# A change to a kernel

A Trainium2 kernel in raw Bass. Each change is traced through the code before it is run; then its result is given, and at the end why.

## The inputs

From the reference program:

~~~python
D_MODEL = 1024
BATCH = 1
SEQ = 256
DEPTH = 2
N_BRANCH = 4
BRANCH_WIDTH = 256
Q_BLOCK = 128
EPS = 1e-6
NEG_BIG = -1e30
DSA_HEADS = 4
DSA_HEAD_DIM = 64
DSA_Q_LATENT = 128
DSA_KV_LATENT = 128
IDX_HEADS = 8
IDX_DIM = 32
TOPK_MAX = 256
RWKV_HEADS = 4
RWKV_HEAD_DIM = 64
RWKV_LORA_W = 64
RWKV_LORA_A = 64
RWKV_LORA_G = 128
RWKV_GN_EPS = 64e-5
MLSTM_HEADS = 4
MLSTM_QK_DIM = 32
MLSTM_V_DIM = 64
MLSTM_CHUNK = 64
CONV_WIDTH = 4
GATE_SOFTCAP = 15.0
FOX_HEADS = 4
FOX_HEAD_DIM = 64
D_FF_DENSE = 2816
N_EXPERTS = 8
TOP_K_EXPERTS = 2
D_FF_EXPERT = 3584
N_DENSE_LAYERS = (DEPTH + 1) // 2
N_MOE_LAYERS = DEPTH // 2
DSA_SPLITS = (DSA_Q_LATENT, DSA_KV_LATENT, IDX_DIM, IDX_HEADS)
RWKV_WIDTH = RWKV_HEADS * RWKV_HEAD_DIM
RWKV_SPLITS = (RWKV_WIDTH, RWKV_WIDTH, RWKV_WIDTH, RWKV_LORA_W, RWKV_LORA_A, RWKV_LORA_G)
FOX_SPLITS = (FOX_HEADS * FOX_HEAD_DIM,) * 3 + (FOX_HEADS,)
GATE_SPLITS = (D_MODEL,) * N_BRANCH
D_IN = sum(GROUP_SPLITS)
~~~

The reference program's inputs, by name, type and shape:

~~~text
x: float32 [1, 256, 1024]
norm_mix_g: float32 [2, 1024]
w_in: float32 [2, 1024, 6964]
dsa_g_cq: float32 [2, 128]
dsa_g_ckv: float32 [2, 128]
dsa_g_kidx: float32 [2, 32]
dsa_w_uq: float32 [2, 128, 4, 128]
dsa_w_qidx: float32 [2, 128, 8, 32]
dsa_w_uv: float32 [2, 4, 128, 64]
rwkv_mu: float32 [2, 1024]
rwkv_w0: float32 [2, 256]
rwkv_w_up: float32 [2, 64, 256]
rwkv_a0: float32 [2, 256]
rwkv_a_up: float32 [2, 64, 256]
rwkv_g_up: float32 [2, 128, 256]
rwkv_k_k: float32 [2, 256]
rwkv_k_a: float32 [2, 256]
rwkv_r_k: float32 [2, 4, 64]
rwkv_ln_g: float32 [2, 256]
rwkv_ln_b: float32 [2, 256]
mlstm_conv_w: float32 [2, 4, 256]
mlstm_conv_b: float32 [2, 256]
mlstm_b_i: float32 [2, 4]
mlstm_b_f: float32 [2, 4]
mlstm_norm_g: float32 [2, 256]
fox_b_f: float32 [2, 4]
w_branch: float32 [2, 4, 256, 1024]
w_out: float32 [2, 1024, 1024]
norm_ffn_g: float32 [2, 1024]
ffn_w1: float32 [1, 1024, 2816]
ffn_w3: float32 [1, 1024, 2816]
ffn_w2: float32 [1, 2816, 1024]
moe_router: float32 [1, 1024, 8]
moe_w1: float32 [1, 8, 1024, 3584]
moe_w3: float32 [1, 8, 1024, 3584]
moe_w2: float32 [1, 8, 3584, 1024]
final_norm_g: float32 [1024]
~~~

## The kernel

This version passes the check below. Parts that the changes do not touch are left out, as marked.

~~~python
import numpy as np
import concourse.bass as bass
import concourse.mybir as mybir
F32 = mybir.dt.float32
F32R = mybir.dt.float32r
ALU = mybir.AluOpType
ACT = mybir.ActivationFunctionType
AX = mybir.AxisListType
P = 128
D = 1024
T = 256
TT = T // P
# ... lines 13 to 34 left out
for _b, _n in enumerate(BRANCH_ORDER):
    for _h in range(2):
        GROUPS[f"gate{_b}{_h}"] = [(Z_GATE + _n * D + _h * 512, 512, 0)]
# ... lines 38 to 46 left out
def _episodes():
    eps, alt = [], 0
    own = {
        "ds_tr": [("dT", 4), ("dTk", 5)],
        "ds_q": [("dQ0", 6), ("dQ1", 7), ("dQi", 4)],
        "ds_dot0": [("dD0_%d" % b, 4 + b) for b in range(4)],
        "ds_dot1": [("dD1_%d" % b, 4 + b) for b in range(4)],
        "ml_D": [("mD0", 4), ("mD1", 5), ("mD2", 6)],
        "ml_qk": [("mQ%d" % h, 4 + h) for h in range(4)],
        "fx_L": [("fL%d" % i, 4 + i) for i in range(4)],
        "fx_T": [("fT%d" % i, 4 + i) for i in range(3)],
        "fx_O": [("fO", 7)],
        "ml_T": [("mT%d" % i, 4 + i) for i in range(3)],
        "ml_N": [("mN", 7)],
        "ml_Y": [("mY", 4)],
        "ds_L": [("dL%d" % i, 4 + i) for i in range(4)],
        "ds_T": [("dP%d" % i, 4 + i) for i in range(3)],
        "ds_O": [("dO0", 7), ("dO1", 4)],
        "ds_Y": [("dY", 5)],
        "rw_lora": [("rKK", 7), ("rW", 4), ("rA", 5), ("rG", 6)],
        "rw_tr": [("rtV", 4), ("rtA", 5), ("rtB", 6), ("rtK", 7), ("rBon", 4)],
        "rw_prod": [("rLT%d" % h, 4 + (1 + h) % 4) for h in range(4)] + [("rKT%d" % h, 4 + (1 + h) % 4) for h in range(4)],
        "rw_x0": [("rX0_0", 4), ("rX0_1", 5)],
        "rw_app": [("rLkV", 4), ("rXA0", 5), ("rXA1", 6)],
        "rw_state": [("rRp", 7), ("rP0", 4), ("rP1", 5), ("rG0", 6), ("rG1", 7), ("rS2", 4), ("rS3", 5)],
        "rw_Y": [("rY", 6)],
        "rw_gn": [("rMean", 7), ("rVar", 4)],
    }
    for j in range(1, 6):
        own["rw_m%d" % j] = [(f"rZ{j}_0", 4), (f"rZ{j}_1", 5), (f"rX{j}_0", 6), (f"rT{j}_0", 7), (f"rX{j}_1", 4), (f"rT{j}_1", 5)]
    own["rw_m5"] = [e for e in own["rw_m5"] if e[0][:2] != "rX"]
    for s in SCHEDULE:
        if s in ("norm_mix", "norm_ffn", "mrg_tr"):
            eps += [(f"{s}{b}", b) for b in range(4)]
        elif s in GROUPS or s.startswith("out"):
            eps += [(s + "a", alt), (s + "b", alt + 1)]
            alt = 2 - alt
        elif s.startswith("br"):
            for h in range(2):
                eps += [(f"{s}{h}a", alt), (f"{s}{h}b", alt + 1)]
                alt = 2 - alt
        else:
            eps += own.get(s, [])
    return eps
EPISODES = _episodes()
EP_BANK = dict(EPISODES)
EP_IN_BANK = [[n for n, b in EPISODES if b == k] for k in range(8)]
EP_NO = {n: EP_IN_BANK[b].index(n) for n, b in EPISODES}
PIECE = 2048
MIX_PIECES = sum(2 if (s in GROUPS or s.startswith("out")) else 1 if s.startswith("br") else 0 for s in SCHEDULE)
DENSE_BLOCKS = FF_DENSE // P
DENSE_GROUPS = -(-DENSE_BLOCKS // 4)
DENSE_PIECES = 4 * DENSE_GROUPS + DENSE_BLOCKS // 2
EXP_GROUPS = FF_EXPERT // 512
EXP_BLOCKS = FF_EXPERT // P
EXP_PIECES = 4 * EXP_GROUPS + EXP_BLOCKS // 2
# ... lines 103 to 112 stand in the diff
THIRDS = HOLD // 32
PLACE_HOLDS = [HOLD if wide else P // 2 for wide in WIDE]
PLACE_MOST = [min(T, 2 * T // max(r, 1)) for r in PLACE_RANK]
OVER_PLACE = list(range(EXPERTS)) + [p for p in range(EXPERTS) if PLACE_MOST[p] > PLACE_HOLDS[p] + HOLD]
OVER_FROM = PLACE_HOLDS + [PLACE_HOLDS[p] + HOLD for p in OVER_PLACE[EXPERTS:]]
# ... lines 118 to 131 stand in the diff
for _l in range(LAYERS):
    for _s in SCHEDULE:
        if _s in SPLIT_GROUPS:
            FIRST_OF[_l, _s] = len(HIGH_SLOT)
            HIGH_SLOT += [0, 1]
        elif _s.startswith("br"):
            FIRST_OF[_l, _s] = len(HIGH_SLOT)
            HIGH_SLOT += [None]
    if _l == 0:
        HIGH_SLOT += [n % HIGH_DENSE for n in range(DENSE_PIECES)]
for _h in HIGH_SLOT:
    SPLIT_NO.append((SPLIT_NO[-1] if SPLIT_NO else 0) + (_h is not None))
SPLIT_LATER = {"gate31": "mrg_tr"}
def next_split(l, s):
    i = SPLIT_GROUPS.index(s) + 1
    if i < len(SPLIT_GROUPS):
        return FIRST_OF[l, SPLIT_GROUPS[i]]
    return FIRST_DENSE if l == 0 else None
def _columns(spec):
    at, out = 0, {}
    for name, n in spec:
        out[name] = (at, n)
        at += n
    return out, at
CONST, N_CONST = _columns([("ident", 128), ("pair_ones", 128), ("pair_mean", 128), ("negtri", 128), ("masks", 256),
                           ("level", 768), ("ident64", 64), ("reset", 256), ("ones", 256), ("before", 128),
                           ("iota", 256), ("pick", 8), ("key", 8), ("place_rank", 8), ("holds", 8), ("over_from", OVERS), ("eps", 1), ("gn_eps", 1), ("one", 1), ("is_f", 1), ("is_i", 1)])
SMALL, N_SMALL = _columns([("w_uq", 512), ("w_qidx", 256), ("w_uv", 256), ("wa_up", 256), ("g_up", 256), ("router", 64),
                           ("g_mix", 8), ("g_ffn", 8), ("mu", 8), ("w0", 2), ("a0", 2), ("k_k", 2), ("k_a", 2), ("r_k", 2),
                           ("ln_g", 2), ("ln_b", 2), ("conv_w", 8), ("conv_b", 2), ("gate_b", 1)])
ROW, N_ROW = _columns([("g_cq", 128), ("g_ckv", 128), ("g_kidx", 32), ("ml_g", 256)])
def constants():
    c = np.zeros((P, N_CONST), np.float32)
    i, j = np.arange(P)[:, None], np.arange(P)[None, :]
    def put(name, value):
        at, n = CONST[name]
        c[:, at:at + n] = value
    put("ident", i == j)
    put("pair_ones", i // 64 == j // 64)
    put("pair_mean", (i // 64 == j // 64) / 64.0)
    put("negtri", np.where(j <= i, 0.0, NEG))
    chunk = i // 64 == j // 64
    put("masks", np.concatenate([(i < j) & chunk, (i <= j) & chunk], 1))
    put("level", np.concatenate([(i < j) & (i // 2 ** (n + 1) == j // 2 ** (n + 1)) & (i // 2 ** n != j // 2 ** n)
                                 for n in range(6)], 1))
    put("ident64", (i % 64) == np.arange(64)[None, :])
    put("reset", (np.arange(256) % 64 != 0)[None, :])
    put("ones", 1.0)
    put("before", i < j)
    put("iota", np.arange(256)[None, :])
    for h in range(4):
        c[[h, 32 + h], CONST["pick"][0] + h] = 1.0
        c[64 + h, CONST["pick"][0] + 4 + h] = 1.0
    put("key", np.where(np.arange(8) == 0, 1e6, -np.arange(8.0))[None, :])
    put("place_rank", np.array(PLACE_RANK, np.float32)[None, :])
    put("holds", np.array(PLACE_HOLDS, np.float32)[None, :])
    put("over_from", np.array(OVER_FROM, np.float32)[None, :])
    put("eps", EPS)
    put("gn_eps", GN_EPS)
    put("one", 1.0)
    put("is_f", i >= 32)
    put("is_i", i < 32)
    return c
def build(nc, x_in, stream, small_in, row_in, const_in, final_in, out):
    sems = {}
    def sem(name):
        if name not in sems:
            sems[name] = nc.alloc_semaphore(name)
        return sems[name]
    def sb(name, shape):
        return nc.alloc_sbuf_tensor(name, shape, F32)
    x = sb("resid", [P, TT, D])
    xn = sb("xn", [P, TT, D])
    small = sb("smalls", [P, N_SMALL])
    row = sb("rows", [P, N_ROW])
    stat = sb("stat", [P, 144])
    over_i = nc.alloc_sbuf_tensor("over_i", [P, 1], mybir.dt.int32)
    place_i = nc.alloc_sbuf_tensor("place_i", [P, EXPERTS + OVERS], mybir.dt.int32)
    slab_at = -(-nc.sbuf_base // 32) * 32
    SLAB = (nc.sbuf_top - slab_at) // 32 * 8
    nc.alloc_sbuf_tensor("slab", [P, SLAB], F32)
    placed = [0]
    def place(name, shape, dtype):
        n = int(np.prod(shape[1:]))
        t = nc.alloc_sbuf_tensor_at(name, shape, dtype, offset=slab_at + 4 * placed[0])
        placed[0] += -(-n // 8) * 8
        assert placed[0] <= SLAB, (name, placed[0], SLAB)
        return t
    def both(name, shape):
        at = placed[0]
        plain = place(name, shape, F32)
# ... lines 223 to 228 stand in the diff
    placed_hT = placed[0]
    hT_h = place("hT_h", [P, KC, T], F32R)
    hT_l = place("hT_l", [P, KC, T], F32R)
    arena_at = placed[0]
    ARENA = SLAB - arena_at
    arena, arena_r = both("arena", [P, ARENA])
    placed[0] = placed_hT
    hT = place("hT", [P, KC, T], F32)
    placed[0] = arena_at
    high_dense = place("high_dense", [P, HIGH_DENSE - HIGH_MIX, PIECE], F32R)
    denseT_h = place("denseT_h", [P, DENSE_BLOCKS, T], F32R)
# ... lines 240 to 265 stand in the diff
        at, n = CONST[name]
        return const_r[:, at:at + n].bitcast(F32) if name in ROUNDED else const[:, at:at + n]
    def exact(name):
        at, n = CONST[name]
        return const_r[:, at:at + n]
    def s_(l, name):
        at, n = SMALL[name]
        return small[:, at:at + n]
    def r_(l, name):
        at, n = ROW[name]
        return row[:, at:at + n]
    top = [0]
    def area(*shape):
        n = int(np.prod(shape))
        a = arena[:, top[0]:top[0] + n]
        top[0] += n
        assert top[0] <= ARENA, top[0]
        if len(shape) == 2:
            a = a.rearrange("p (a b) -> p a b", a=shape[0])
        if len(shape) == 3:
            a = a.rearrange("p (a b c) -> p a b c", a=shape[0], b=shape[1])
        if len(shape) == 4:
            a = a.rearrange("p (a b c d) -> p a b c d", a=shape[0], b=shape[1], c=shape[2])
        return a
    yT = area(4, 2, T)
    gates = area(2, TT, D)
    Zr = area(8, T + 1)
    shared = top[0]
    z_lat = area(TT, 512)
    z_mvo = area(TT, 512)
    z_idx = area(TT, 40)
    conv_in = area(2, T + 3)
    conv = area(2, T)
    conv_s = area(2, T)
    g_pre, g_tmp, g_exp, g_cum, g_pos, g_key = (area(T) for _ in range(6))
    g_pos_h, g_key_h, g_pos_l, g_key_l = (arena_r[:, top[0] - n * T:top[0] - n * T + T] for n in (6, 4, 2, 1))
    foxq, foxk = area(2, T), area(2, T)
    probs = area(TT, 4, T)
    probsT = area(12, P)
    relu = area(8, T)
    mlP = relu.rearrange("p a b -> p (a b)").rearrange("p (a b c) -> p a b c", a=TT, b=4)
    lat_n = area(TT, 2, P)
    lat_sq = area(TT, 2, P)
    ki4 = area(TT, 4, 32)
    ki_sq = area(TT, 32)
    latT = area(2, T)
    kiT = area(T)
    dsq = area(4, T)
    qiT = area(2, T)
    score_r = arena_r[:, top[0]:top[0] + TT * T].rearrange("p (a b) -> p a b", a=TT)
    score = area(TT, T)
    best = area(TT, 8)
    dsO = relu[:, 0:4, :]
    cell = area(TT, 256)
    cell_sq = lat_sq.rearrange("p a b c -> p a (b c)")
    osig = conv_s
# ... lines 322 to 350 left out
    yexp = area(D)
    rank = area(TT, EXPERTS + 1)
    took = area(TT, EXPERTS + 1)
    weight = area(TT, EXPERTS + 1)
    rtmp = area(TT, 64)
    over = area(8)
    of_expert = area(8, EXPERTS)
    of_place = area(8, EXPERTS + OVERS + 1)
    sits = area(EXPERTS, EXPERTS)
    placing = yexp[:, 0:512].rearrange("p (q a e) -> p q a e", q=8, a=EXPERTS)
    outranks = yexp[:, 512:512 + EXPERTS * EXPERTS].rearrange("p (a e) -> p a e", a=EXPERTS)
    key, ranked = over[:, 0:8], rtmp[:, 0, 0:8]
    assert top[0] <= ARENA - D
    final_g = arena[:, ARENA - D:ARENA]
    def bank2(name, n=T):
        return pb[EP_BANK[name]][:, :].rearrange("p (a b) -> p a b", a=512 // n)
    def bank(name):
        return pb[EP_BANK[name]]
    def full(eng, l, name):
        b = EP_BANK[name]
        eng.wait_ge(sem(f"bank{b}_full"), l * len(EP_IN_BANK[b]) + EP_NO[name] + 1)
    def drained(eng, l, name):
        b = EP_BANK[name]
        eng.wait_ge(sem(f"bank{b}_free"), l * len(EP_IN_BANK[b]) + EP_NO[name] + 1)
    def freed(name):
        return sem(f"bank{EP_BANK[name]}_free")
    def begin(eng, l, name):
        b = EP_BANK[name]
        before = l * len(EP_IN_BANK[b]) + EP_NO[name]
        if before:
            eng.wait_ge(sem(f"bank{b}_free"), before)
    def filled(name):
        return sem(f"bank{EP_BANK[name]}_full")
    HEADS = [(h, h // 2, slice(64 * (h % 2), 64 * (h % 2) + 64)) for h in range(4)]
    def tsl(tt):
        return slice(tt * P, tt * P + P)
    ctx_block = nc.Block()
    block = ctx_block.__enter__()
    @block.sync
    def _(sp):
        sp.dma_start(x[:, :, :], x_in.rearrange("b (t p) d -> p (b t) d", p=P)).then_inc(sem("x_in"), 16)
        sp.dma_start(const[:, :], const_in).then_inc(sem("const_in"), 16)
        def load(n, before, i=None, step=0):
            src = stream[n] if i is None else stream[bass.ds(i * step + n, 1)].rearrange("a p n -> (a p) n")
            if before is not None:
                sp.wait_ge(sem("piece_used"), before + 1 if i is None else i * step + (before + 1))
            sp.dma_start(raw(n), src).then_inc(piece_in(n), 16)
        load(0, None)
        sp.dma_start(small[:, :], small_in[0]).then_inc(sem("small0_in"), 16)
        load(1, None)
        sp.dma_start(row[:, :], row_in[0:1, :].broadcast_to([P, N_ROW])).then_inc(sem("row0_in"), 16)
        for n in range(2, RING):
            load(n, None)
        rounds = FIRST_EXPERT // RING - 1
        with sp.Fori(0, rounds) as i:
            for s in range(RING):
# ... lines 407 to 428 stand in the diff
            sp.wait_ge(sem("main_down"), EXPERTS)
# ... lines 430 to 437 stand in the diff
        sp.wait_ge(sem("out_stored"), 16 * TT)
    @block.tensor
    def _(pe):
        mm = nc.tensor.matmul
        pend = [0]
        ident = c_("ident")
        def smm(o, lhsT, rhs, start, stop):
            ins = mm(o, lhsT, rhs, start=start, stop=stop)
            if pend[0]:
                ins.then_inc(sem("piece_used"), pend[0])
                pend[0] = 0
            return ins
        def arrived(n, e=None):
            uses = 16 * RING_USES[n]
            pe.wait_ge(piece_in(n), uses if e is None else e * (16 * EXP_PIECES // RING_OVER) + uses)
        def is_split(n):
            pe.wait_ge(sem("split_lo"), SPLIT_NO[n])
        def parts(o, lhs, rhs, first, last):
            (lh, ll), (rh, rl) = lhs, rhs
            a = smm(o, lh, rh, first, False)
            smm(o, lh, rl, False, False)
            return a, smm(o, ll, rh, False, last)
        def wparts(n, k, width, cols):
            return tuple(w.rearrange("p (k n) -> p k n", n=width)[:, k, cols] for w in (high(n), low(n)))
        def hparts(k, cols=slice(0, T)):
            return hT_h[:, k, cols], hT_l[:, k, cols]
        def fm_part(o, n0, kk, at, width, first=True, last=True):
            is_split(n0 + kk)
            for k in range(4):
                _, ins = parts(o, wparts(n0 + kk, k, 512, slice(at, at + width)), hparts(4 * kk + k),
                               first and kk == 0 and k == 0, last and kk == 1 and k == 3)
            return ins
        def tm_part(o, n0, kk, tt, at=0, width=512, first=True, last=True):
            is_split(n0 + kk)
            for k in range(4):
                _, ins = parts(o, hparts(4 * kk + k, tsl(tt)), wparts(n0 + kk, k, 512, slice(at, at + width)),
                               first and kk == 0 and k == 0, last and kk == 1 and k == 3)
            return ins
        quarters = {}
        def quarter(l, step):
            q = quarters.get((l, step), 0)
            quarters[l, step] = q + 1
            n0 = FIRST_OF[l, step]
            kk, side = divmod(q, 2)
            ep = step + "ab"[side]
            if kk == 0:
                begin(pe, l, ep)
            if step == "z_ml" or step == "out0":
                drained(pe, l, ("norm_mix" if step == "z_ml" else "mrg_tr") + ("3" if kk else "1"))
            if step not in ("z_ml", "z_fox", "z_rw0", "z_rw1"):
                ins = tm_part(bank(ep)[:, :], n0, kk, side)
            elif step == "z_ml" and side:
                fm_part(bank(ep)[0:96, 0:T], n0, kk, 256, 96, last=False)
                for tt in range(TT):
                    ins = tm_part(bank(ep)[:, T + 40 * tt:T + 40 * tt + 40], n0, kk, tt, 352, 40, first=False, last=tt == 1)
            else:
# ... lines 494 to 497 left out
            elif side:
                ins.then_inc(sem("piece_used"), 1)
# ... lines 500 to 514 left out
        def branch_half(l, bi):
# ... lines 516 to 519 left out
            if half == 0:
                arrived(n)
# ... lines 522 to 524 left out
            for tt, ep in ((0, f"br{bi}{half}a"), (1, f"br{bi}{half}b")):
                begin(pe, l, ep)
                for k in range(2):
                    ins = smm(bank(ep)[:, :], yT[:, yi, k, tsl(tt)],
                              raw(n).rearrange("p (k n) -> p k n", k=2)[:, k, half * 512:half * 512 + 512], k == 0, k == 1)
# ... lines 530 to 591 left out
        def probs_transposes(l, eps, src):
            for i, ep in enumerate(eps):
                begin(pe, l, ep)
                for j in range(4):
                    h, tt, sblk = (j, 0, 0) if i == 0 else (2 * (i - 1) + j // 2, 1, j % 2)
                    ins = nc.tensor.transpose(bank(ep)[:, j * P:j * P + P], src[:, tt, h, sblk * P:sblk * P + P], ident)
# ... lines 598 to 702 left out
        def rw_tr(l):
            def turn(ep, src):
                begin(pe, l, ep)
                for tt in range(TT):
                    for blk in range(2):
                        ins = nc.tensor.transpose(bank(ep)[:, tt * 256 + blk * P:tt * 256 + blk * P + P], src(blk, tt), ident)
# ... lines 709 to 720 left out
        def rw_prod(l):
            for pre, src in (("rLT", sa), ("rKT", k2)):
                for h, blk, ps in HEADS:
                    ep = f"{pre}{h}"
                    begin(pe, l, ep)
                    for tt in range(TT):
                        ins = mm(bank2(ep)[:, tt, :].rearrange("p (a b) -> p a b", a=2), src[ps, blk, tsl(tt)],
# ... lines 728 to 907 left out
        def dense():
            drained(pe, 0, "norm_ffn1")
            for g in range(DENSE_GROUPS):
                base = 0 if g % 2 else 4
                blocks = range(4 * g, min(4 * g + 4, DENSE_BLOCKS))
                for w in range(2):
                    n0 = FIRST_DENSE + 4 * g + 2 * w
                    for b in blocks:
                        if w == 0 and b >= 8:
                            pe.wait_ge(sem("dense_mul"), b - 7)
                        for k in range(KC):
# ... lines 919 to 925 left out
                            if b == blocks[-1] and k == 4:
                                first.then_inc(sem("piece_used"), 1)
# ... lines 928 to 945 left out
        pe.wait_ge(sem("const_ready"), 1)
        pe.wait_ge(sem("small0_in"), 16)
        mixer(0)
        dense()
        pe.wait_ge(sem("small1_in"), 16)
        mixer(1)
        def route():
            drained(pe, 1, "norm_ffn1")
            drained(pe, 1, "norm_ffn3")
            for tt in range(TT):
                for k in range(KC):
                    ins = mm(pb[4][:, tt * 8:tt * 8 + 8], hT[:, k, tsl(tt)], s_(1, "router")[:, k * 8:k * 8 + 8], start=k == 0, stop=k == KC - 1)
            ins.then_inc(sem("router_logits"), 1)
            pe.wait_ge(sem("took_done"), 1)
            E1 = EXPERTS + 1
            mm(pb[5][:, 0:E1], c_("before"), took[:, 0, :], start=True, stop=True)
            mm(pb[5][:, E1:2 * E1], c_("ones")[:, 0:P], took[:, 0, :], start=True, stop=False)
            mm(pb[5][:, E1:2 * E1], c_("before"), took[:, 1, :], start=False, stop=True)
            mm(pb[5][:, 2 * E1:3 * E1], c_("ones")[:, 0:P], took[:, 0, :], start=True, stop=False)
            mm(pb[5][:, 2 * E1:3 * E1], c_("ones")[:, 0:P], took[:, 1, :], start=False, stop=True).then_inc(sem("ranks"), 1)
        def gather(tag, wide):
            width = HOLD if wide else P // 2
            for b in range(2):
                for j in range(4):
                    k = 4 * b + j
                    for tt in range(TT):
                        ins = mm(pb[2 + b][:, j * width:j * width + width], xn[:, tt, k * P:k * P + P], pick[:, tt, 0:width],
                                 start=tt == 0, stop=tt == 1)
                ins.then_inc(sem(tag + "gathered"), 1)
            width = HOLD if wide else P
            for tt in range(TT):
                ins = nc.tensor.transpose(pb[7][0:width, tsl(tt)], pickg[:, tt, 0:width], ident)
            ins.then_inc(sem(tag + "gathered"), 1)
        def scatter(tag, s, wide, tt):
            for half in range(2):
                if tt == 1:
                    pe.wait_ge(sem(tag + "added"), s * 4 + (half + 1))
                if wide:
                    ins = mm(pb[4 + half][:, :], pickT[0:HOLD, tsl(tt)], yexp[0:HOLD, half * 512:half * 512 + 512], start=True, stop=True)
                else:
                    hs = slice(64 * half, 64 * half + 64)
                    ins = mm(pb[4 + half][:, :], pickT[hs, tsl(tt)], yexp[hs, 0:512], start=True, stop=True)
                ins.then_inc(sem(tag + "scattered"), 1)
        def side_by_side(bank0, lhsT, rhs, wide, first, last):
            if wide:
                for r in range(THIRDS):
                    for q in range(4):
                        ins = smm(pb[bank0 + r // 2][32 * q:32 * q + 32, 256 * (r % 2):256 * (r % 2) + 256],
                                  lhsT[:, 32 * r:32 * r + 32], rhs[:, 256 * q:256 * q + 256], first and r % 2 == 0, last and r != 0)
            else:
                for half in range(2):
                    ins = smm(pb[bank0][64 * half:64 * half + 64, :], lhsT[:, 0:64], rhs[:, 512 * half:512 * half + 512], first, last)
            return ins
        def up(tag, first, wide, k, g, e):
            if g >= 2:
# ... lines 1001 to 1007 stand in the diff
                if c == KC - 1:
                    ins.then_inc(sem(tag + "up"), 1)
                    pend[0] = 1
                elif c % 2:
                    ins.then_inc(sem("piece_used"), 1)
        def turn(tag, wide, k, g):
            pe.wait_ge(sem(tag + "act"), k * EXP_GROUPS + (g + 1))
            if g >= 1:
                pe.wait_ge(sem(tag + "actT"), k * EXP_GROUPS + g)
            for j in range(THIRDS if wide else 2):
                ins = nc.tensor.transpose(pb[6][:, j * P:j * P + P], act[:, g % 2, j * P:j * P + P], ident)
            ins.then_inc(sem(tag + "turned"), 1)
# ... lines 1020 to 1027 stand in the diff
                    at = b if wide else 4 * (b // 4) + 2 * (b % 2) + b % 4 // 2
                    ins = side_by_side(4, actT[:, at, :], raw(n).rearrange("p (k n) -> p k n", k=2)[:, i, :],
                                       wide, b == 0, b == EXP_BLOCKS - 1)
                if c < EXP_BLOCKS // 2 - 1:
                    ins.then_inc(sem("piece_used"), 1)
            ins.then_inc(sem(tag + "down"), 1)
            pend[0] = 1
        def yexp_ready(tag, s, wide, o):
            pe.wait_ge(sem(tag + "yexp"), s + 1)
            if wide:
                pe.wait_ge(sem(tag + "yexp_more"), o + 1)
        def expert(tag, first, wide, before, after, k, s, o, e=None):
            pe.wait_ge(sem(tag + "hsel"), k + 1)
            up(tag, first, wide, k, 0, e)
            if s is not None:
                yexp_ready(tag, s, before, o)
                scatter(tag, s, before, 0)
            up(tag, first, wide, k, 1, e)
            turn(tag, wide, k, 0)
            if s is not None:
                scatter(tag, s, before, 1)
            for g in range(2, EXP_GROUPS):
                up(tag, first, wide, k, g, e)
                turn(tag, wide, k, g - 1)
            if after is not None:
                pe.wait_ge(sem(tag + "pick"), k + 2)
                pe.wait_ge(sem(tag + "pickT"), k + 1)
                gather(tag, after)
            turn(tag, wide, k, EXP_GROUPS - 1)
            if s is not None:
                pe.wait_ge(sem(tag + "added"), s * 4 + 4)
            down(tag, first, wide, k, e)
        route()
        pe.wait_ge(sem("main_pick"), 1)
        gather("main_", WIDE[0])
        for i in range(EXPERTS):
            expert("main_", FIRST_EXPERT + i * EXP_PIECES, WIDE[i], WIDE[i - 1] if i else None,
                   WIDE[i + 1] if i + 1 < EXPERTS else None, i, i - 1 if i else None, sum(WIDE[:i - 1]) if i else None)
        yexp_ready("main_", EXPERTS - 1, WIDE[-1], sum(WIDE[:-1]))
        for tt in range(TT):
            scatter("main_", EXPERTS - 1, WIDE[-1], tt)
        pe.wait_ge(sem("over_known"), 1)
        more = pe.value_load(over_i[0:1, 0:1], min_val=0, max_val=1)
        with pe.If(more > 0):
            pe.wait_ge(sem("over_ready"), 1)
            pe.wait_ge(sem("over_pick"), 1)
            gather("over_", True)
            for half in range(2):
                ins = mm(pb[4 + half][:, :], yexp[:, 0:P], yexp[:, 0:512], start=True, stop=True)
            ins.then_inc(sem("over_down"), 1)
            pend[0] = 1
            with pe.Fori(0, OVERS) as e:
                expert("over_", PIECES, True, True, True, e, e, e, e)
            pend[0] = 0
            yexp_ready("over_", OVERS, True, OVERS)
            for tt in range(TT):
                scatter("over_", OVERS, True, tt)
    @block.scalar
    def _(act_e):
# ... lines 1087 to 1092 left out
        def split_hi(n, used=None):
            act_e.wait_ge(piece_in(n), 16 * RING_USES[n])
            if used is not None:
                act_e.wait_ge(sem("piece_used"), used + 1)
            a(high(n), raw(n), ACT.Copy).then_inc(sem("split_hi"), 1)
# ... lines 1098 to 1107 left out
        def evac_hT_high(l, step, gains):
            for b in range(4):
                full(act_e, l, f"{step}{b}")
                for kk in range(2):
                    k = 2 * b + kk
                    a(hT_h[:, k, :], pb[b][:, kk * T:kk * T + T], ACT.Copy, scale=gains[:, k:k + 1] if gains is not None else 1.0)\
                        .then_inc(sem("hT_high"), 1)
        def evac_hT(l, step, gains):
            for b in range(2):
                full(act_e, l, f"{step}{b}")
                for kk in range(2):
                    k = 2 * b + kk
                    ins = a(hT[:, k, :], pb[b][:, kk * T:kk * T + T], ACT.Copy, scale=gains[:, k:k + 1] if gains is not None else 1.0)
# ... lines 1121 to 1136 left out
        def step_act(l, s):
            if s == "norm_mix":
                norm_stats(l, 2 * l)
                split_hi(FIRST_OF[l, SPLIT_GROUPS[0]])
                act_e.wait_ge(sem(f"small{l}_in"), 16)
# ... lines 1142 to 1291 left out
        for l in range(LAYERS):
            for s in SCHEDULE:
                following = next_split(l, s) if s in SPLIT_GROUPS else None
                if following is not None:
# ... lines 1296 to 1303 left out
            if l == 0:
# ... lines 1305 to 1314 left out
                for n in range(DENSE_PIECES):
                    if n >= HIGH_MIX:
# ... lines 1317 to 1348 left out
        def expert(tag, wide, before, k, s):
            if before:
                yexp_more(tag, s)
            for g in range(EXP_GROUPS + 1):
# ... lines 1353 to 1356 left out
                if g == 2:
                    if s is not None:
# ... lines 1359 to 1363 left out
        for i in range(EXPERTS):
            expert("main_", WIDE[i], WIDE[i - 1] if i else None, i, i - 1 if i else None)
# ... lines 1366 to 1369 left out
        with act_e.If(more > 0):
            act_e.wait_ge(sem("over_ready"), 1)
            with act_e.Fori(0, OVERS) as e:
                expert("over_", True, True, e, e)
# ... lines 1374 to 1379 left out
    def _(ve):
# ... lines 1381 to 1392 left out
        def split_lo(n):
            ve.wait_ge(sem("split_hi"), SPLIT_NO[n])
            tt_(low(n), raw(n), high(n).bitcast(F32), ALU.subtract).then_inc(sem("split_lo"), 1)
# ... lines 1396 to 1400 left out
        def evac_hT_low(l, step, gains, before):
            for b in range(4):
                for kk in range(2):
                    k = 2 * b + kk
                    if kk == 0:
                        ve.wait_ge(sem("hT_high"), before + k + 2)
                    hi = hT_h[:, k, :].bitcast(F32)
                    if gains is None:
# ... lines 1409 to 1412 left out
        def evac_hT(l, step, gains):
            for b in range(2, 4):
                full(ve, l, f"{step}{b}")
                for kk in range(2):
                    k = 2 * b + kk
                    if gains is None:
# ... lines 1419 to 1439 left out
        def step_vec(l, s):
            if s == "norm_mix":
                norm_rows(2 * l)
                split_lo(FIRST_OF[l, SPLIT_GROUPS[0]])
                ve.wait_ge(sem(f"small{l}_in"), 16)
# ... lines 1445 to 1492 left out
            elif s == "ds_norm":
                drained(ve, l, "z_lata")
                drained(ve, l, "z_latb")
                ve.wait_ge(sem(f"row{l}_in"), 16)
# ... lines 1497 to 1760 left out
        for l in range(LAYERS):
            for s in SCHEDULE:
                following = next_split(l, s) if s in SPLIT_GROUPS else None
                if following is not None:
# ... lines 1765 to 1771 left out
            if l == 0:
# ... lines 1773 to 1781 left out
                for n in range(DENSE_PIECES):
                    if n >= HIGH_MIX:
# ... lines 1784 to 1835 left out
        def places():
# ... lines 1837 to 1842 left out
            link(stt(key, tokens, 8.0, c_("key"), ALU.mult, ALU.add))
            link(tt_(outranks, key.unsqueeze(1).broadcast_to([P, EXPERTS, EXPERTS]),
                     key.unsqueeze(2).broadcast_to([P, EXPERTS, EXPERTS]), ALU.is_gt))
# ... lines 1846 to 1851 left out
            v.tensor_copy(place_i[:, 0:EXPERTS], of_place[:, 6, 0:EXPERTS]).then_inc(sem("placed"), 1)
            link(tt_(key, of_place[:, 7, 0:EXPERTS], c_("holds"), ALU.subtract))
            link(v.tensor_reduce(rtmp[:, 1, 0:1], key, AX.X, ALU.max))
# ... lines 1855 to 1909 left out
        def expert(tag, wide, before, k, s, following):
            hsel_in(tag, wide, k)
            if s is not None:
                yexp_in(tag, s, before)
            for g in range(1, EXP_GROUPS + 1):
                gate_up(tag, wide, k, g - 1)
                if s is not None and g <= TT:
# ... lines 1917 to 1925 left out
        for i in range(EXPERTS):
            expert("main_", WIDE[i], WIDE[i - 1] if i else None, i, i - 1 if i else None, lambda: choose_place(i + 1))
# ... lines 1928 to 1931 left out
        with ve.If(more > 0):
            ve.wait_ge(sem("main_added"), 4 * EXPERTS)
            def choose_over(at):
                choose("over_", True, bass.ds(at, 1))
            v.memset(yexp[:, :], 0.0).then_inc(sem("over_ready"), 1)
            choose_over(EXPERTS)
            with ve.Fori(0, OVERS) as e:
                expert("over_", True, True, e, e, lambda: choose_over(ve.snap(e + (EXPERTS + 1))))
# ... lines 1940 to 1947 left out
            ve.wait_ge(sem("norm_std"), TT * 2 * LAYERS + tt + 1)
            link(v.reciprocal(stat[:, 4 + tt:5 + tt], stat[:, 2 + tt:3 + tt]))
            stt(xn[:, tt, :], x[:, tt, :], stat[:, 4 + tt:5 + tt], final_g, ALU.mult, ALU.mult).then_inc(sem("out_ready"), 1)
    @block.gpsimd
    def _(gp):
        lt = LQ.rearrange("p h t n -> p (h t) n")[:, :, 0:P]
        lvl = c_("level").rearrange("p (a b) -> p a b", a=6)
        for l in range(LAYERS):
            if l == 0:
                gp.wait_ge(sem("const_in"), 16)
            else:
                drained(gp, l - 1, "norm_ffn3")
                gp.dma_start(small[:, :], small_in[l]).then_inc(sem(f"small{l}_in"), 16)
                gp.dma_start(row[:, :], row_in[l:l + 1, :].broadcast_to([P, N_ROW])).then_inc(sem(f"row{l}_in"), 16)
            drained(gp, l, "rLT3")
            for j in range(1, 6):
                if j >= 3:
                    full(gp, l, f"rZ{j - 2}_1")
                nc.gpsimd.tensor_tensor(lev[:, j % 2, :, :], lt, lvl[:, j:j + 1, :].broadcast_to([P, 8, P]), ALU.mult)\
                  .then_inc(sem("rw_level"), 1)
        drained(gp, 1, "out1b")
        gp.dma_start(final_g, final_in.broadcast_to([P, D])).then_inc(sem("final_in"), 16)
    ctx_block.__exit__(None, None, None)
def lay_out(inputs):
    f = {k: np.ascontiguousarray(a) for k, a in inputs.items()}
    pieces = np.zeros((PIECES, P, PIECE), np.float32)
    def columns(n, w):
        v = w.reshape(2, 4, P, w.shape[1]).transpose(0, 2, 1, 3)
        pieces[n:n + 2].reshape(2, P, 4, 512)[:, :, :, :w.shape[1]] = v
        return n + 2
    def rows(n, w):
        m = w.shape[0] // 256
        pieces[n:n + m].reshape(m, P, 2, D)[...] = w.reshape(m, 2, P, D).transpose(0, 2, 1, 3)
        return n + m
    n = 0
    for l in range(LAYERS):
        for s in SCHEDULE:
            if s in GROUPS:
                w = np.zeros((D, 512), np.float32)
                for src, width, dst in GROUPS[s]:
                    w[:, dst:dst + width] = f["w_in"][l][:, src:src + width]
                n = columns(n, w)
            elif s[:2] == "br":
                n = rows(n, f["w_branch"][l, BRANCH_ORDER[int(s[2])]])
            elif s[:3] == "out":
                h = int(s[3])
                n = columns(n, f["w_out"][l][:, 512 * h:512 * h + 512])
        if l == 0:
            for g in range(DENSE_GROUPS):
                for w in (f["ffn_w1"][0], f["ffn_w3"][0]):
                    n = columns(n, w[:, 512 * g:512 * g + 512])
            n = rows(n, f["ffn_w2"][0])
    for e in range(EXPERTS):
        for g in range(EXP_GROUPS):
            for side, w in enumerate((f["moe_w1"][0, e], f["moe_w3"][0, e])):
                v = w[:, 512 * g:512 * g + 512].reshape(4, 2, P, 4, P).transpose(0, 2, 1, 3, 4)
# ... lines 2004 to 2009 stand in the diff
        at, width = SMALL[name]
        small[l, rows_, at:at + width] = value
    for l in range(LAYERS):
        put(l, "w_uq", f["dsa_w_uq"][l].reshape(P, 512))
        put(l, "w_qidx", f["dsa_w_qidx"][l].reshape(P, 256))
        put(l, "w_uv", f["dsa_w_uv"][l].transpose(1, 0, 2).reshape(P, 256))
        put(l, "wa_up", f["rwkv_w_up"][l], slice(0, 64))
        put(l, "wa_up", f["rwkv_a_up"][l], slice(64, 128))
        put(l, "g_up", f["rwkv_g_up"][l])
        put(l, "g_mix", f["norm_mix_g"][l].reshape(KC, P).T)
        put(l, "g_ffn", f["norm_ffn_g"][l].reshape(KC, P).T)
        put(l, "mu", f["rwkv_mu"][l].reshape(8, P).T)
        for name, src in (("w0", "rwkv_w0"), ("a0", "rwkv_a0"), ("k_k", "rwkv_k_k"), ("k_a", "rwkv_k_a"),
                          ("r_k", "rwkv_r_k"), ("ln_g", "rwkv_ln_g"), ("ln_b", "rwkv_ln_b"), ("conv_b", "mlstm_conv_b")):
            put(l, name, f[src][l].reshape(2, P).T)
        put(l, "conv_w", f["mlstm_conv_w"][l].reshape(8, P).T)
        for at, src in ((0, "mlstm_b_i"), (32, "mlstm_b_f"), (64, "fox_b_f")):
            put(l, "gate_b", f[src][l].reshape(4, 1), slice(at, at + 4))
    put(1, "router", f["moe_router"][0].reshape(KC, P, EXPERTS).transpose(1, 0, 2).reshape(P, 64))
    row = np.concatenate([f[k] for k in ("dsa_g_cq", "dsa_g_ckv", "dsa_g_kidx", "mlstm_norm_g")], axis=1)
    return {"x": f["x"], "stream": pieces, "small": small, "row": row, "const": constants(),
            "final_g": f["final_norm_g"].reshape(1, D)}
def kernel(**inputs):
    import concourse.bacc as bacc
    from concourse.bass_utils import run_bass_kernel_spmd
    arrays = lay_out(inputs)
    nc = bacc.Bacc("TRN2", target_bir_lowering=False, num_devices=1)
    args = [nc.dram_tensor(k, a.shape, F32, kind="ExternalInput").ap() for k, a in arrays.items()]
    out = nc.dram_tensor("y", (1, T, D), F32, kind="ExternalOutput").ap()
    build(nc, *args, out)
    r = run_bass_kernel_spmd(nc, [arrays], core_ids=[0])
    return r.results[0]["y"]
~~~

## The check

Each version is built for the chip and then run in the instruction-level simulator with its race detector on. The run must end, and the outputs must be finite and agree with the reference within bounds. A version can fail by a data race, a semaphore race, a deadlock, NaN or inf, wrong values, a read of memory that it has not written, or a refusal by the build. The simulator fills memory that was never written with NaN and refuses most reads of bytes that still belong to an earlier tile.

## Change 1, to the kernel above

~~~diff
--- before.py
+++ after.py
@@ -103,10 +103,13 @@
 FIRST_DENSE = MIX_PIECES
 FIRST_EXPERT = 2 * MIX_PIECES + DENSE_PIECES
 PIECES = FIRST_EXPERT + EXPERTS * EXP_PIECES
-RING, RING_EXPERT, RING_OVER = 5, 17, 14
+RING, RING_EXPERT, RING_OVER = 5, 16, 14
 HIGH_MIX, HIGH_DENSE = 2, 4
 assert EXP_PIECES % RING_OVER == 0
-EXPERT_SLOTS = [(FIRST_EXPERT + i) % RING for i in range(RING)] + list(range(RING, RING_EXPERT))
+PAIRS, PAIRS_OVER, PAIRS_LOW = RING_EXPERT // 2, RING_OVER // 2, 3
+LEFT_AT = [max(n for n in range(FIRST_EXPERT - RING, FIRST_EXPERT) if 2 * i + 1 >= RING or n % RING in (2 * i, 2 * i + 1)) for i in range(PAIRS)]
+PAIR_SLOTS = sorted(range(PAIRS_LOW), key=lambda i: LEFT_AT[i]) + list(range(PAIRS_LOW, PAIRS))
+assert EXP_PIECES % 2 == 0
 PLACE_RANK = [0, 4, 1, 5, 2, 6, 3, 7]
 WIDE = [True, False, True, False, True, False, True, False]
 HOLD = 96
@@ -118,14 +121,18 @@
 assert all(PLACE_MOST[p] <= f + HOLD for p, f in list(zip(OVER_PLACE, OVER_FROM))[EXPERTS:])
 OVERS = len(OVER_PLACE)
 def ring_slot(n):
-    if n < FIRST_EXPERT:
-        return n % RING
+    assert n < FIRST_EXPERT
+    return n % RING
+def pair_slot(n):
     if n < PIECES:
-        return EXPERT_SLOTS[(n - FIRST_EXPERT) % RING_EXPERT]
-    return EXPERT_SLOTS[(n - PIECES) % RING_OVER]
+        return PAIR_SLOTS[(n - FIRST_EXPERT) // 2 % PAIRS]
+    return PAIR_SLOTS[(n - PIECES) // 2 % PAIRS_OVER]
 RING_USES = []
 for _n in range(PIECES + EXP_PIECES):
-    RING_USES.append(1 + sum(ring_slot(_m) == ring_slot(_n) for _m in range(_n)))
+    if _n < FIRST_EXPERT:
+        RING_USES.append(_n // RING + 1)
+    else:
+        RING_USES.append(1 + sum(pair_slot(_m) == pair_slot(_n) for _m in range(FIRST_EXPERT + (_n - FIRST_EXPERT) % 2, _n, 2)))
 SPLIT_GROUPS = [s for s in SCHEDULE if s in GROUPS or s.startswith("out")]
 FIRST_OF = {}
 HIGH_SLOT, SPLIT_NO = [], []
@@ -223,6 +230,7 @@
         placed[0] = at
         return plain, place(name + "_r", shape, F32R)
     const, const_r = both("consts", [P, N_CONST])
+    placed_ring = placed[0]
     ring_a, ring_a_r = both("ring_a", [P, RING, PIECE])
     placed_high = placed[0]
     high_a = place("high_a", [P, HIGH_MIX, PIECE], F32R)
@@ -240,26 +248,32 @@
     denseT_l = place("denseT_l", [P, DENSE_BLOCKS, T], F32R)
     dsil = place("dsil", [P, 4, T], F32)
     placed[0] = placed_high
-    ring_b = place("ring_b", [P, HIGH_MIX, PIECE], F32)
+    placed[0] += HIGH_MIX * PIECE
     hsel = place("hsel", [P, KC, HOLD], F32)
     actT = place("actT", [P, EXP_BLOCKS, HOLD], F32)
     pickT = place("pickT", [P, T], F32)
     assert placed[0] <= arena_at
     placed[0] = arena_at
-    ring_c = place("ring_c", [P, RING_EXPERT - RING - HIGH_MIX, PIECE], F32)
+    pairs_high = place("pairs_high", [P, PAIRS - PAIRS_LOW, 2 * PIECE], F32)
     experts_at = placed[0] - arena_at
+    placed[0] = placed_ring
+    pairs_low = place("pairs_low", [P, PAIRS_LOW, 2 * PIECE], F32)
+    assert placed[0] <= placed_hT
+    def pair(n):
+        i = pair_slot(n)
+        return pairs_low[:, i, :] if i < PAIRS_LOW else pairs_high[:, i - PAIRS_LOW, :]
     def raw(n):
-        i = ring_slot(n)
-        if i < RING:
-            return ring_a[:, i, :]
-        return ring_b[:, i - RING, :] if i < RING + HIGH_MIX else ring_c[:, i - RING - HIGH_MIX, :]
+        if n < FIRST_EXPERT:
+            return ring_a[:, ring_slot(n), :]
+        at = (n - FIRST_EXPERT) % 2 * PIECE
+        return pair(n)[:, at:at + PIECE]
     def low(n):
         return ring_a_r[:, ring_slot(n), :]
     def high(n):
         i = HIGH_SLOT[n]
         return high_a[:, i, :] if i < HIGH_MIX else high_dense[:, i - HIGH_MIX, :]
     def piece_in(n):
-        return sem(f"piece{ring_slot(n)}_in")
+        return sem(f"piece{ring_slot(n)}_in" if n < FIRST_EXPERT else f"pair{pair_slot(n)}_in")
     pb = [nc.alloc_psum_tensor(f"bank{i}", [P, 512], F32) for i in range(8)]
     ROUNDED = ("negtri", "pick", "ident")
     def c_(name):
@@ -407,22 +421,28 @@
                 load(RING + s, s, i, RING)
         for n in range(RING * (rounds + 1), FIRST_EXPERT):
             load(n, n - RING)
-        def load_placed(p, j, n, before, e=None):
+        def load_pair(p, j, n, before, e=None):
             if before is not None:
-                sp.wait_ge(sem("piece_used"), before + 1 if e is None else e * EXP_PIECES + (before + 1))
-            sp.dma_start(raw(n), stream[bass.ds(p * EXP_PIECES + (FIRST_EXPERT + j), 1)].rearrange("a p n -> (a p) n"))\
-              .then_inc(piece_in(n), 16)
-        for n in range(FIRST_EXPERT, FIRST_EXPERT + RING - 1):
-            load(n, n - RING)
-        drained(sp, 1, "out1b")
-        for n in range(FIRST_EXPERT + RING - 1, FIRST_EXPERT + EXP_PIECES):
-            load(n, n - RING_EXPERT if n >= FIRST_EXPERT + RING_EXPERT else None)
+                sp.wait_ge(sem("piece_used"), before + 2 if e is None else e * EXP_PIECES + (before + 2))
+            src = stream[n:n + 2] if p is None else stream[bass.ds(p * EXP_PIECES + (FIRST_EXPERT + j), 2)]
+            sp.dma_start(pair(n), src.rearrange("a p n -> (a p n)").rearrange("(p n) -> p n", p=P)).then_inc(piece_in(n), 16)
+        drained_out = False
+        for j in range(0, EXP_PIECES, 2):
+            n = FIRST_EXPERT + j
+            left = LEFT_AT[pair_slot(n)]
+            if j < RING_EXPERT and left < FIRST_EXPERT - 1:
+                load_pair(None, j, n, left - 1)
+            else:
+                if not drained_out:
+                    drained(sp, 1, "out1b")
+                    drained_out = True
+                load_pair(None, j, n, n - RING_EXPERT if j >= RING_EXPERT else None)
         sp.wait_ge(sem("placed"), 1)
         for i in range(1, EXPERTS):
             expert = sp.value_load(place_i[0:1, i:i + 1], min_val=0, max_val=EXPERTS - 1)
-            for j in range(EXP_PIECES):
+            for j in range(0, EXP_PIECES, 2):
                 n = FIRST_EXPERT + i * EXP_PIECES + j
-                load_placed(expert, j, n, n - RING_EXPERT)
+                load_pair(expert, j, n, n - RING_EXPERT)
         sp.wait_ge(sem("over_known"), 1)
         more = sp.value_load(over_i[0:1, 0:1], min_val=0, max_val=1)
         with sp.If(more > 0):
@@ -430,8 +450,8 @@
             sp.wait_ge(sem("over_placed"), 1)
             with sp.Fori(0, OVERS) as e:
                 expert = sp.value_load(place_i[0:1, bass.ds(e + EXPERTS, 1)], min_val=0, max_val=EXPERTS - 1)
-                for j in range(EXP_PIECES):
-                    load_placed(expert, j, PIECES + j, PIECES + j - RING_OVER, e)
+                for j in range(0, EXP_PIECES, 2):
+                    load_pair(expert, j, PIECES + j, PIECES + j - RING_OVER, e)
         for tt in range(TT):
             sp.wait_ge(sem("out_ready"), tt + 1)
             sp.dma_start(out.rearrange("b (t p) d -> p (b t) d", p=P)[:, tt, :], xn[:, tt, :]).then_inc(sem("out_stored"), 16)
@@ -1001,7 +1021,7 @@
                 pe.wait_ge(sem(tag + "act"), k * EXP_GROUPS + (g - 1))
             for c in range(KC):
                 n = first + 4 * g + c // 2
-                if c % 2 == 0:
+                if c % 4 == 0:
                     arrived(n, e)
                 ins = side_by_side(2 * (g % 2), hsel[:, c, :], raw(n).rearrange("p (k n) -> p k n", k=2)[:, c % 2, :],
                                    wide, c == 0, c == KC - 1)
@@ -1020,8 +1040,8 @@
         def down(tag, first, wide, k, e):
             for c in range(EXP_BLOCKS // 2):
                 n = first + 4 * EXP_GROUPS + c
-                arrived(n, e)
                 if c % 2 == 0:
+                    arrived(n, e)
                     pe.wait_ge(sem(tag + "actT"), k * EXP_GROUPS + (c // 2 + 1))
                 for i in range(2):
                     b = 2 * c + i
@@ -2004,6 +2024,8 @@
                 pieces[n:n + 4].reshape(4, P, 2, 4, 2, P)[:, :, :, :, side, :] = v
             n += 4
         n = rows(n, f["moe_w2"][0, e])
+        two = pieces[n - EXP_PIECES:n].reshape(EXP_PIECES // 2, 2, P, PIECE)
+        two.reshape(EXP_PIECES // 2, P, 2, PIECE)[...] = two.transpose(0, 2, 1, 3).copy()
     assert n == PIECES
     small = np.zeros((LAYERS, P, N_SMALL), np.float32)
     def put(l, name, value, rows_=slice(None)):
~~~

### Trace

1. The hunks, in order.
 - Constants: RING_EXPERT goes from 17 to 16. PAIRS, PAIRS_OVER, PAIRS_LOW, LEFT_AT and PAIR_SLOTS are new; EXPERT_SLOTS goes.
 - `ring_slot` is limited to n < FIRST_EXPERT, `pair_slot` is added, and RING_USES is computed in two forms.
 - `placed_ring` is recorded.
 - SBUF: `ring_b` and `ring_c` become `pairs_low` (over the ring and part of high_a) and `pairs_high` (arena). `raw` and `piece_in` are redirected, with semaphores `pair{i}_in`.
 - SP: `load_placed` becomes `load_pair`, two pieces per DMA. The first expert's loads are rewritten, and so are the loops for later and over experts.
 - PE: `arrived` is called once per pair in `up` and `down`.
 - Host: expert pieces are interleaved pairwise.

2. Sizes. EXP_GROUPS = 3584/512 = 7 and EXP_BLOCKS = 28, so EXP_PIECES = 28 + 14 = 42, or 21 pairs. PAIRS = 8 and PAIRS_OVER = 7. Both 42 % 14 and 42 % 2 are 0. Each expert starts at FIRST_EXPERT + 42i, so the parity of (n - FIRST_EXPERT) equals that of the piece inside its expert. PIECES - FIRST_EXPERT = 336 is even too.

3. SBUF. With `placed_ring` as 0, ring_a holds 0..10240 words and high_a 10240..14336. `pairs_low` is 3*4096 = 12288 words: pair 0 lies on ring slots 0 and 1, pair 1 on slots 2 and 3, pair 2 on slot 4 and high_a[0]. It ends before hsel, which starts at 14336 because of `placed[0] += HIGH_MIX * PIECE`. `pairs_high` is 5*4096 = 20480 words. The old ring_c was (17-5-2)*2048 = 20480, so `experts_at` is unchanged. No space is added.

4. Can an early pair load overwrite a ring slot in use? LEFT_AT for pair 0 is the last n with n % 5 in (0, 1), for pair 1 the last with n % 5 in (2, 3). For pair 2, `2 * i + 1 >= RING` is 5 >= 5, so it is FIRST_EXPERT-1. FIRST_EXPERT % 5 depends on lines left out, but the code handles every residue. When `left < FIRST_EXPERT - 1`, `load_pair(None, j, n, left - 1)` waits for piece_used >= left + 1, so all pieces up to left are used. Both slots' last users are at most left. The reads of raw by the splits precede those uses through split_hi, split_lo and `is_split`.

5. Could that wait hang because the last mixing piece's piece_used increment is pended? The largest value waited for is at most FIRST_EXPERT-1. The old loop's last early load, n = FIRST_EXPERT+3, waited for n-5+1 = FIRST_EXPERT-1 as well. That value needs only pieces up to FIRST_EXPERT-2, which is out1's kk = 0 piece, and `elif side` increments for such a piece. No new value is demanded.

6. The other first loads. A pair whose LEFT is FIRST_EXPERT-1, pair 2 and pairs 3..7 always, comes after `drained(sp, 1, "out1b")`. PAIR_SLOTS sorts the low pairs by LEFT, so early ones come first and one wait suffices for the rest. Is the last mixing piece finished by then? The drain of out1b follows its last matmul, and the Trainium skill's page on TensorE says matmuls complete in program order, so out1a's matmuls are done also. That covers slot 4, high_a[0] and the slot of FIRST_EXPERT-1. The arena is entered after the same drain as ring_c was.

7. Reloads in the main part. At j = 16, before = n-16 and the wait is piece_used >= n-14: both pieces n-16 and n-15 consumed. First value: FIRST_EXPERT+2. Middle, expert 1 pair 0, n = FIRST_EXPERT+42: waits for FIRST_EXPERT+28, pieces 26 and 27 used. These are pair 13, slot index 13 % 8 = 5; n is pair 21, 21 % 8 = 5. The slots agree. Last, pair 167: index 7, after pair 159, index 7.

8. Can the doubled granularity deadlock? The PE at pair q needs its load, which needs piece_used through pair q-8. Pended increments lag by one piece only and are flushed by the next smm. That smm works on a pair needing a count about 14 lower, so it is not blocked.

9. Arrival counts. One DMA gives 16 per pair. RING_USES for an expert piece counts same-parity pieces with the same slot, so pieces 0 and 1 give 1, hence 16. Piece 16 is pair 8, slot index 0, uses 2, hence 32. A second DMA on one pair semaphore is issued only after the PE has used the first, so the mixed-completion hazard of two DMAs in flight on one semaphore does not arise. Main gives each slot 168/8 = 21 uses.

10. Over experts. Pair q of the first trip (q = 0..6) uses slot index q, last used in main by pair 160+q, finished at PIECES-14+2q. The wait is PIECES+2q-14+2 = PIECES-12+2q, which is stricter by two. At q = 6 it is PIECES, reached when the first over smm flushes the pended one; that smm needs only q = 0, which waited for PIECES-12. Trip e adds 42 to the wait. At j = 0, e = 1 it waits for PIECES+30: pieces 28 and 29, pair 14, index 0. The arrival offset is 16*42/14 = 48 per trip, matching 21/7 = 3 loads of 16.

11. PE waits. `up`: `c % 4 == 0` gives c = 0 and 4, pieces 4g and 4g+2, both even; c = 2 and 6 use the odd partner brought by the same DMA. `down`: n = first + 28 + c with c even, 14 pieces. The `actT` wait stays at even c. Each used piece is covered by the full count of its pair.

12. Data layout. Does the DMA agree with the host? The host writes `two.transpose(0, 2, 1, 3).copy()` into a contiguous view shaped [21, P, 2, PIECE]; the copy prevents self-overlap. n after `rows` is the expert's end, so the slice covers its 42 pieces. The DMA flattens two pieces and splits as (p n) with 4096 words per partition. Partition p gets row p of the even piece, then of the odd one, as `at = (n - FIRST_EXPERT) % 2 * PIECE` selects. The flattening is contiguous, source [128, 4096] against `pair(n)` [128, 4096]. The dynamic start peaks at FIRST_EXPERT + 7*42 + 40, plus 2 = PIECES, in bounds.

13. Stale names. `ring_slot` now asserts n < FIRST_EXPERT; its printed callers are raw, low and piece_in, and split calls have mixing or dense n. RING_USES below FIRST_EXPERT, n//5+1, equals the old count. EXPERT_SLOTS, ring_b and ring_c have no printed use left. Lines 322 to 350 are left out.

14. Weighing. The riskiest new access is the early write of pairs 0 or 1 over ring slots; `load_pair(None, j, n, left - 1)` closes it, and for pair 2 over high_a[0] the out1b drain does. Counts, slots and layout agree on first, middle and last trips. A small doubt remains over how the builder takes the two-piece dynamic rearrange. The version is expected to pass.

Verdict before the run: it passes the check (chance of passing: 90 in 100).

### Result

The version passed the check. It also gave the right result on a Trainium2 chip.

## Why change 1 passed

A near version failed with a data race:

~~~text
RaceCondition: Single-core race (core 0)
WRITE(pairs_low_67) without proper synchronization with prior op READ(high_a_53) which is PE instruction #4379, but this WRITE is only synchronized with PE instructions through #4365. The current op is SDMA packets on HWDGE queue of SP (qSPDynamicHW) engines 0,1,2,3,4,5,6,7,8,9,10,11,12,13,14,15 (#112 on engine 0).
Prior Instruction I-6823 :  PE Matmult out=[dt.float32@bank3_set:[[512, 128], [1, 512]]] in=[dt.float32r@high_a_53_set:[[4096, 128], [1, 512]], dt.float32r@hT_l_55_set+128:[[2048, 128], [1, 128]]] start_tensor_calc=False stop_tensor_calc=False tile_size=(128, 128) tile_position=(0, 0) 
[cut]
~~~

From that version to this one:

~~~diff
--- before.py
+++ after.py
@@ -108,5 +108,5 @@
 assert EXP_PIECES % RING_OVER == 0
 PAIRS, PAIRS_OVER, PAIRS_LOW = RING_EXPERT // 2, RING_OVER // 2, 3
-LEFT_AT = [max([0] + [n for n in range(FIRST_EXPERT - RING, FIRST_EXPERT) if n % RING in (2 * i, 2 * i + 1)]) for i in range(PAIRS)]
+LEFT_AT = [max(n for n in range(FIRST_EXPERT - RING, FIRST_EXPERT) if 2 * i + 1 >= RING or n % RING in (2 * i, 2 * i + 1)) for i in range(PAIRS)]
 PAIR_SLOTS = sorted(range(PAIRS_LOW), key=lambda i: LEFT_AT[i]) + list(range(PAIRS_LOW, PAIRS))
 assert EXP_PIECES % 2 == 0
@@ -431,5 +431,5 @@
             n = FIRST_EXPERT + j
             left = LEFT_AT[pair_slot(n)]
-            if j < RING_EXPERT and j < 2 * PAIRS_LOW - 2 and left < FIRST_EXPERT - 1:
+            if j < RING_EXPERT and left < FIRST_EXPERT - 1:
                 load_pair(None, j, n, left - 1)
             else:
~~~

The easiest break is pair 2. Five ring slots of 2048 words end at word 10240, while `pairs_low` pair 2 covers words 8192 to 12288: ring slot 4 and all of `high_a[0]`. The last user of slot 4 says nothing about `high_a[0]`, which the PE still reads for out1's first piece, FIRST_EXPERT-2. The clause `2 * i + 1 >= RING` (5 >= 5) gives pair 2 a `LEFT_AT` of FIRST_EXPERT-1. The test `left < FIRST_EXPERT - 1` then fails, and the load goes behind `drained(sp, 1, "out1b")`.

The near version computed pair 2 from `n % RING in (2 * i, 2 * i + 1)` alone, so from slot 4. Its extra guard `j < 2 * PAIRS_LOW - 2` limits early loads by position j (0 and 2), but `PAIR_SLOTS` is sorted by `LEFT_AT`, so pair 2 can hold one of those positions. The message shows this: a WRITE of `pairs_low_67` against PE #4379 reading the start of `high_a_53` with `hT_l` into bank3, the write being ordered only through #4365. That bank3 is out1b is likely, since the schedule is not printed.

The rule comes from the code and message: a write over two buffers must wait for the last reader of both. Pairs 0 and 1 lie in the ring only, so `left - 1` is enough for them.

The trace in hindsight. The forecast was right. Steps 3, 4 and 6 decided it: step 3 places pair 2 on "slot 4 and high_a[0]", step 4 gets FIRST_EXPERT-1 from 5 >= 5, and step 6 puts that load after the out1b drain. Recounted: 42 pieces and 21 pairs per expert, 168 main pairs and 21 uses per slot, the over waits PIECES-12+2q and PIECES+30, 48 per trip, and the stream slice's exclusive end of FIRST_EXPERT+336 (last piece FIRST_EXPERT+335). Step 5 rests partly on lines left out of `quarter`; step 4 leaves FIRST_EXPERT % 5 open but covers each residue. The pass settles the doubt in step 14 about the two-piece dynamic rearrange, and the chip run gave the right result too.

To carry over. When a DMA target is widened so that it spans two former buffers, check that its wait covers the last reader of each buffer. A guard on load position does not do this when the order of slots is itself sorted.
